# A change to a kernel

A Trainium2 kernel in raw Bass. Each change is traced through the code before it is run; then its result is given, and at the end why.

## The inputs

From the reference program:

~~~python
D_MODEL = 1024
BATCH = 1
SEQ = 256
DEPTH = 2
PLE_DIM = 256
D_FF = 2816
EPS = 1e-6
ROPE_THETA = 10000.0
RET_THETA = 10000.0
N_NORMS = 7
A_HEADS = 4
A_DK = 128
A_DV = 128
A_CHUNK = 64
B_Q_HEADS = 8
B_KV_HEADS = 2
B_HEAD_DIM = 64
B_WINDOW = 128
B_BLOCK = 128
C_HEADS = 4
C_DK = 256
C_DV = 512
C_CHUNK = 128
N_EVEN = (DEPTH + 1) // 2
N_ODD = DEPTH // 2
A_KW = A_HEADS * A_DK
A_VW = A_HEADS * A_DV
B_QW = B_Q_HEADS * B_HEAD_DIM
B_KW = B_KV_HEADS * B_HEAD_DIM
EVEN_SPLITS = [A_KW, 2 * A_KW, 2 * A_KW + A_VW, 2 * A_KW + 2 * A_VW, 2 * A_KW + 2 * A_VW + B_QW,
               2 * A_KW + 2 * A_VW + B_QW + B_KW]
EVEN_IN = 2 * A_KW + 2 * A_VW + B_QW + 2 * B_KW
EVEN_OUT = A_VW + B_QW
C_KW = C_HEADS * C_DK
C_VW = C_HEADS * C_DV
ODD_SPLITS = [C_KW, 2 * C_KW, 2 * C_KW + C_VW]
ODD_IN = 2 * C_KW + 2 * C_VW
ODD_OUT = C_VW
GRID_W = 64
CTX_LEN = 256
N_MIXERS = 3
POOL_WINDOWS = (2, 4, 8, 16)
POOL_GROUPS = 4
POOL_GW = D_MODEL // POOL_GROUPS
HEAD_DIM = 128
def setup_inputs(seed=0):
    out = dict(first_inputs(seed))
    for name, value in second_inputs(seed + 1).items():
        if name != "x":
            out[name + "_2"] = value
    return out
def setup_inputs(seed=0):
    import zlib
    import numpy as np
    out = dict(_drawn_inputs(seed))
    spreads = {}
    factors = {'hgrn_lb': 5.278,
     'ctx_2': 8.0,
     'ada_b_2': 2.848,
     'norm_g_2': 8.0,
     'pool_scale_2': 8.0,
     'attn_q_g_2': 8.0,
     'attn_k_g_2': 8.0,
     'final_g_2': 2.838}
    for name, (base, spread) in spreads.items():
        noise = np.random.default_rng([zlib.crc32(name.encode()), seed]).standard_normal(out[name].shape)
        drawn = base * np.exp(spread * noise) if base else spread * noise
        out[name] = __import__('jax').numpy.asarray(drawn.astype(out[name].dtype))
    for name, factor in factors.items():
        out[name] = (out[name] * factor).astype(out[name].dtype)
    return out
~~~

## The kernel

This version passes the check below. Parts that the changes do not touch are left out, as marked.

~~~python
from contextlib import ExitStack
import numpy as np
import concourse.bass as bass
from concourse import mybir
F32 = mybir.dt.float32
F32R = mybir.dt.float32r
I32 = mybir.dt.int32
ACT = mybir.ActivationFunctionType
ALU = mybir.AluOpType
AX_X = mybir.AxisListType.X
P = 128
D = 1024
KT = D // P
SEQ = 256
MT = SEQ // P
SLAB = 2048
NSLOT = 3
EPS = 1e-6
D_FF = 2816
FFN_STEPS = D_FF // 256
MLP_H = 4096
MLP_STEPS = MLP_H // 512
EVEN_IN = 2816
# ... lines 24 to 29 stand in the diff
def shape_tables():
    p = np.arange(P)
    t = np.zeros((P, C_END), np.float32)
    t[:, C_IDENT:C_TRI] = np.eye(P)
    same = (p[:, None] // 64) == (p[None, :] // 64)
    t[:, C_TRI:C_SUF] = same & (p[:, None] <= p[None, :])
    t[:, C_SUF:C_IND] = same & (p[:, None] > p[None, :])
    t[:, C_IND:C_SWA] = (p[:, None] // 64) == np.arange(2)[None, :]
    big = np.float32(-1e30)
    t[:, C_SWA:C_SWA + 128] = np.where(p[None, :] > p[:, None], 0, big)
    t[:, C_SWA + 128:C_INV] = np.where(p[None, :] <= p[:, None], 0, big)
# ... lines 41 to 47 stand in the diff
    col = (tok % 64).astype(np.float32)[:, None] * inv
    ax = np.stack([np.cos(row), np.cos(col), np.sin(row), np.sin(col)], 1).reshape(MT, P, 128)
    t[:, C_AX:C_END] = ax.transpose(1, 0, 2).reshape(P, 256)
    lg = np.log1p(-np.exp2(-5.0 - np.arange(4)))
    diff = (p[None, :] - p[:, None]).astype(np.float64)
    same_c = np.where(diff[None] >= 0, np.exp(np.maximum(diff, 0)[None] * lg[:, None, None]), 0)
    cross = np.exp((diff + 128)[None] * lg[:, None, None])
    decay = np.stack([same_c, cross], 1) * 256 ** -0.5
    decay = np.ascontiguousarray(decay.transpose(2, 0, 1, 3).reshape(P, 1024).astype(np.float32))
    cnt = []
    for win in (2, 4, 8, 16):
        lo = np.clip(tok - win // 2, 0, SEQ)
        hi = np.clip(tok + win - win // 2, 0, SEQ)
        cnt.append(1.0 / (hi - lo))
    pool = np.broadcast_to(np.stack(cnt).reshape(1, 1024), (P, 1024)).astype(np.float32)
    return t, decay, np.ascontiguousarray(pool)
class Ring:
# ... lines 65 to 69 left out
    def take(self):
        self.next += 1
        return self.back(1)
# ... lines 73 to 75 left out
    def loop(self, eng, n, per, body):
        for i in range(n):
            body(i)
def build(nc, T, out):
    with ExitStack() as ctx:
        def sb(name, shape, dt=F32):
            return ctx.enter_context(nc.sbuf_tensor(name, shape, dt))
        sems = {}
        def S(name):
            if name not in sems:
                sems[name] = ctx.enter_context(nc.semaphore(name))
            return sems[name]
        raw = sb("raw", [P, NSLOT, SLAB])
        w_hi = sb("w_hi", [P, NSLOT, SLAB], F32R)
        w_lo = sb("w_lo", [P, NSLOT, SLAB], F32R)
        h_lat = sb("h_lat", [P, MT, D])
        h_ctx = sb("h_ctx", [P, MT, D])
        xt_hi = sb("xt_hi", [P, KT, SEQ], F32R)
# ... lines 94 to 100 stand in the diff
        table = sb("table", [P, 1024])
        const = sb("const", [P, C_END])
        norm_t = sb("norm_t", [P, 2 * N_NORMS * KT])
        adab_t = sb("adab_t", [P, 2 * ADA_T])
        vec_t = sb("vec_t", [P, 56])
        ada_t = sb("ada_t", [P, 2 * ADA_T, 2])
        mod = sb("mod", [P, 2, 2, 2, KT])
        rope_cos = sb("rope_cos", [P, MT, 160])
        rope_sin = sb("rope_sin", [P, MT, 160])
        ssq = sb("ssq", [P, 4, MT])
        rstd = sb("rstd", [P, 4, MT])
        ssq_h = sb("ssq_h", [P, 32])
        rstd_h = sb("rstd_h", [P, 32])
        minus_half = sb("minus_half", [P, 32])
        zeros = sb("zeros", [P, 512], mybir.dt.bfloat16)
        pos_i = sb("pos_i", [P, MT], I32)
        small = sb("small", [P, 256])
        ps = ctx.enter_context(nc.psum_tensor("ps", [P, 8, 512], F32))
        ident = const[:, C_IDENT:C_TRI]
# ... lines 120 to 123 left out
        def region(a, *shape):
            n = int(np.prod(shape))
            names = "abcde"[:len(shape)]
            spec = f"p ({' '.join(names)}) -> p {' '.join(names)}"
            return arena[:, a:a + n].rearrange(spec, **dict(zip(names, shape)))
        def cut(ap, *shape):
            names = "abcde"[:len(shape)]
            spec = f"p ({' '.join(names)}) -> p {' '.join(names)}"
            return ap.rearrange(spec, **dict(zip(names, shape)))
# ... lines 133 to 137 left out
        def rows(w):
            return w.rearrange("(k p) n -> p k n", p=P)
        def dst(slot, k):
            return raw[:, slot, :].rearrange("p (k n) -> p k n", k=k)
        def halves(src, k):
            return [(src[:, i * k // 2:(i + 1) * k // 2, :],
                     lambda s, i=i: dst(s, k)[:, i * k // 2:(i + 1) * k // 2, :]) for i in range(2)]
        def ffn_up(l, which, half, j):
            w = T[f"ffn{which}_w_in"][l].rearrange("(k p) (u n) -> p k u n", p=P, u=2)
            return [(w[:, 4 * half:4 * half + 4, u, bass.ds(j * 256, 256)],
                     lambda s, u=u: raw[:, s, :].rearrange("p (k u n) -> p k u n", k=4, u=2)[:, :, u, :])
                    for u in range(2)]
        def wide(w, k0):
            return halves(rows(w)[:, bass.ds(k0, 2), :], 2)
        def block4(w, half, col):
            return halves(rows(w)[:, 4 * half:4 * half + 4, bass.ds(col, 512)], 4)
# ... lines 154 to 160 stand in the diff
        sg = region(1024, MT, 512)
        p_in = region(2048, MT, 256)
        gate_s = region(4096, MT, D)
        z_s = region(6144, MT, D)
# ... lines 165 to 178 left out
        lb_in = cut(table[:], 2, 512)
# ... lines 180 to 185 left out
        qTo = cut(tmp[:], 8, SEQ)
# ... lines 187 to 190 left out
        t_buf = cut(tmp[:], KT, SEQ)
        dec = small[:, 0:16]
        mx = small[:, 16:32]
        nm = small[:, 32:48]
        es = small[:, 48:64]
        sm = small[:, 64:80]
# ... lines 197 to 203 stand in the diff
        xn_ctx = region(4224, MT, D)
        out_t = region(4224, MT, D)
        relu_s = region(13312, MT, 512)
        PAD = 8
        A = region(6272, KT, SEQ + 2 * PAD)
        B = region(8448, KT, SEQ + 2 * PAD)
        C = region(10624, 6, SEQ + 2 * PAD)
        pool_w = region(12288, KT, 256)
        pooled = (region(1024, KT, SEQ), region(4224, KT, SEQ))
        inv_cnt = cut(table[:], 4, SEQ)
# ... lines 214 to 222 left out
        qT_a = cut(tmp[:], 8, SEQ)
# ... lines 224 to 226 left out
        qk_g = cut(table[:, 0:256], 2, P)
# ... lines 228 to 235 left out
        def ada_of(l, part, v):
            return ada_t[:, l * ADA_T + part * KT:l * ADA_T + (part + 1) * KT, v]
        block = ctx.enter_context(nc.Block())
        @block.sync
        def _(sp):
            sp.dma_start(h_lat[:], T["x"][0].rearrange("(m p) d -> p m d", p=P)).then_inc(S("x_in"), 16)
            sp.dma_start(const[:], T["const_tab"]).then_inc(S("const_in"), 16)
            a = tmp[:, 0:384].rearrange("p (j n) -> p j n", j=3)
            sp.dma_start(a[0:112, 0, :], T["norm_g"].rearrange("l n (k c) -> (l n k) c", c=P)).then_inc(S("vec_in"), 16)
            sp.dma_start(a[0:96, 1, :], T["ada_b_2"].rearrange("l (k c) -> (l k) c", c=P)).then_inc(S("vec_in"), 16)
            sp.dma_start(a[0:32, 2, :], T["norm_g_2"].rearrange("l n (k c) -> (l n k) c", c=P)).then_inc(S("vec_in"), 16)
            sp.dma_start(a[32:40, 2, :], T["c_2"].rearrange("b (k c) -> (b k) c", c=P)).then_inc(S("vec_in"), 16)
            sp.dma_start(a[40:48, 2, :], T["c_ctx_2"].rearrange("(k c) -> k c", c=P)).then_inc(S("vec_in"), 16)
            sp.dma_start(a[48:56, 2, :], T["pool_scale_2"].rearrange("b (k c) -> (b k) c", c=P)).then_inc(S("vec_in"), 16)
            sp.dma_start(pos_i[:], T["positions"][0].rearrange("(m p) -> p m", p=P),
                         allow_slow_non_contiguous=True).then_inc(S("pos_in"), 16)
            ring = Ring()
            def load(what):
                slot, uses = ring.take()
                if not isinstance(uses, int) or uses > 1:
# ... lines 256 to 274 stand in the diff
                for col, width in EVEN_CHUNKS:
                    if width == 256:
                        load(tall(w, col))
                    else:
                        load(block4(w, 0, col))
                        load(block4(w, 1, col))
                for j in range(4):
                    load(wide(T["even_w_out"][0], 2 * j))
            def ple(l):
                load(wide(T["ple_w_proj"][l], 0))
                for j in range(4):
                    load(wide(T["ple_w_gate"][l], 2 * j))
            def odd():
                def chunk(c, _):
                    for half in range(2):
                        load(block4(T["odd_w_in"][0], half, c * 512))
                ring.pairs(sp, ODD_IN // 512, chunk)
                for j in range(8):
                    load(wide(T["odd_w_out"][0], 2 * j))
            def mlp(l):
                w1, w2 = T["mlp_w1_2"][l], T["mlp_w2_2"][l]
                def step(i):
                    load(block4(w1, 0, (i + 1) * 512))
                    load(block4(w1, 1, (i + 1) * 512))
                    load(wide(w2, 4 * i))
                    load(wide(w2, 4 * i + 2))
                load(block4(w1, 0, 0))
                load(block4(w1, 1, 0))
# ... lines 303 to 316 stand in the diff
            for c in (0, 1, 2, 3, 2, 3):
                for half in range(2):
                    load(block4(T["attn_w_qkv_2"][0], half, 512 * c))
            for j in range(4):
                load(wide(T["attn_w_o_2"][0], 2 * j))
            mlp(1)
            for m in range(MT):
                sp.wait_ge(S("out_ready"), m + 1)
                sp.dma_start(out[0, m * P:(m + 1) * P], out_t[:, m]).then_inc(S("stored"), 16)
            sp.wait_ge(S("stored"), 32)
        @block.tensor
        def _(pe):
            ring = Ring()
            n = {k: 0 for k in ("xt", "epi", "pj", "ada", "gain", "xn", "mlp")}
            def three(dst, a_hi, a_lo, slot, c0, width, start, stop):
                hi, lo = w_hi[:, slot, c0:c0 + width], w_lo[:, slot, c0:c0 + width]
                pe.matmul(dst, a_hi, hi, start=start, stop=False)
                pe.matmul(dst, a_hi, lo, start=False, stop=False)
                return pe.matmul(dst, a_lo, hi, start=False, stop=stop)
            def slab(slot, uses, half):
                pe.wait_ge(S(f"lo{slot}"), 2 * uses - 1 + half)
            def turn(dst, src, to=ident):
                k = src.shape[0]
                return pe.transpose(dst, src, to[0:k, 0:k])
            def xt_fill(src, order=(0, 1, 2, 3), of_h=False):
                for b in order:
                    if of_h and n["epi"] and b % 2 == 0:
                        pe.wait_ge(S("h_upd"), 4 * n["epi"] - 2 + b)
                    if b == 3 and n["ada"]:
                        pe.wait_ge(S("ada_cols"), n["ada"])
# ... lines 347 to 352 left out
            def up(out0, sig0, wait_xt=False):
                for half in range(2):
                    slot, uses = ring.take()
                    if wait_xt:
                        pe.wait_ge(S("xt_ready"), n["xt"] - 2 + 2 * half)
                    for quarter in range(2):
# ... lines 359 to 367 left out
                        last.then_inc(S(f"used{slot}"), 1)
            def add_rows(a_hi, a_lo, k0, first, final, out0=0, sig0="acc0"):
                slot, uses = ring.take()
                for k in range(2):
                    slab(slot, uses, k)
# ... lines 373 to 379 left out
                    last.then_inc(S(f"used{slot}"), 1)
# ... lines 381 to 386 left out
            def hidden(tag, j, tiles):
                pe.wait_ge(S(tag + "h1"), 2 * j + 2)
                for b in range(tiles // 2):
                    for k in range(2):
                        for m in range(MT):
# ... lines 392 to 441 stand in the diff
                    pe.wait_ge(S("pj_dve"), n["pj"] + c - 1)
                up(4 + 2 * (c % 2), "pj0", wait_xt)
            pe.wait_ge(S("const_in"), 16)
            pe.wait_ge(S("vec_in"), 96)
# ... lines 446 to 451 left out
            ffn(0)
            acc_is_free()
            xt_fill(h_lat, of_h=True)
            for c, (_, width) in enumerate(EVEN_CHUNKS):
# ... lines 456 to 458 left out
                slot, uses = ring.take()
                for half in range(2):
                    slab(slot, uses, half)
                    for m in range(MT):
                        for k in range(4 * half, 4 * half + 4):
                            last = three(ps[:, 6 + m, 0:256], xt_hi[:, k, m * P:(m + 1) * P],
                                         xt_lo[:, k, m * P:(m + 1) * P], slot, k * 256, 256, k == 0, k == KT - 1)
                        if half == 1 and m == 0:
                            last.then_inc(S("pj0"), 1)
                    last.then_inc(S(f"used{slot}"), 1)
# ... lines 469 to 656 left out
            def mlp(xn):
                base = MLP_STEPS * n["mlp"]
# ... lines 659 to 665 left out
                def down(i, final):
                    pe.wait_ge(S("m_ht"), base + i + 1)
                    add_rows(ht_hi, ht_lo, 0, False, False)
                    add_rows(ht_hi, ht_lo, 2, False, final)
                def step(i):
                    hidden("m_", base + i, 4)
                    up(4, "m_up0")
                    down(i, False)
# ... lines 674 to 689 left out
            for v in range(2):
# ... lines 691 to 693 left out
                pe.wait_ge(S("pool_w_in"), 16)
                pe.wait_ge(S("pooled"), v + 1)
                for m in range(MT):
# ... lines 697 to 700 left out
                    last.then_inc(S("acc0" if m == 0 else "pool_y"), 1)
# ... lines 702 to 727 left out
            for v, (src, c0) in enumerate(((YCK, 0), (YQK, 1024))):
                for g in range(4):
                    for m in range(MT):
                        c = c0 + g * P
                        at = (g % 2) * SEQ + m * P
# ... lines 733 to 777 left out
        def _(act):
            ring = Ring()
            n = {k: 0 for k in ("xt", "sq", "epi", "pj", "gain", "mlp")}
            def split():
                slot, uses = ring.take()
                act.wait_ge(S(f"raw{slot}"), 32 * uses)
                for half in range(2):
                    if not isinstance(uses, int) or uses > 1:
                        act.wait_ge(S(f"used{slot}"), 2 * uses - 3 + half)
                    c = slice(half * 1024, half * 1024 + 1024)
                    act.activation(w_hi[:, slot, c], raw[:, slot, c], ACT.Copy).then_inc(S(f"hi{slot}"), 1)
            def xt_turn(scale=None, bias=None, order=(0, 1, 2, 3)):
                for b in order:
                    act.wait_ge(S("xt_ps"), n["xt"] + 1)
                    n["xt"] += 1
                    if scale is None:
                        last = act.activation(t_buf[:, 2 * b:2 * b + 2, :], cut(bank(4 + b), 2, SEQ), ACT.Copy)
                    else:
                        for k in range(2):
                            kt = 2 * b + k
                            last = act.activation(t_buf[:, kt, :], ps[:, 4 + b, k * SEQ:(k + 1) * SEQ], ACT.Identity,
                                                  bias=0.0 if bias is None else bias[:, kt:kt + 1],
# ... lines 800 to 808 left out
            def wait_used(k):
                slot, uses = ring.back(k)
                act.wait_ge(S(f"used{slot}"), 2 * uses)
            def acc_when_done(m):
                if m == 0:
                    act.wait_ge(S("acc0"), n["epi"] + 1)
                else:
                    wait_used(3)
                return acc(m)
# ... lines 818 to 827 stand in the diff
                if run == 0:
                    split()
                    split()
                split()
                squares(lambda m: h_lat[:, m, :])
                def swish(j, k_back):
                    for m in range(MT):
                        if m == 0:
                            act.wait_ge(S("f_up0"), j + 1)
                        else:
                            wait_used(k_back)
                        act.activation(sg[:, m, 0:256], ps[:, 4 + m, 0:256], ACT.Silu,
                                       scale=rstd[:, k, m:m + 1]).then_inc(S("f_sg"), 1)
# ... lines 841 to 864 stand in the diff
            act.wait_ge(S("vec_set"), 3)
            act.activation(small[:, 0:16], vec_t[:, 32:48], ACT.Silu).then_inc(S("silu_c"), 1)
            ffn(0)
            act.wait_ge(S("rope_ang"), 1)
# ... lines 869 to 875 left out
            for c, (col, width) in enumerate(EVEN_CHUNKS):
# ... lines 877 to 879 left out
                act.activation(Ye[:, 0, col:col + width], ps[:, 4 + 2 * (c % 2), 0:width], ACT.Copy,
# ... lines 881 to 883 left out
            for b in range(2):
                act.wait_ge(S("e_qk_ps"), b + 1)
                act.activation(qT[:, 2 * b:2 * b + 2, :], cut(bank(b), 2, SEQ), ACT.Copy).then_inc(S("e_qT"), 1)
# ... lines 887 to 900 left out
            for b in range(0, 6, 2):
                act.wait_ge(S("e_pT"), b + 1)
                act.activation(PT[:, b, :], bank(b), ACT.Copy).then_inc(S("e_PTa"), 1)
# ... lines 904 to 911 left out
            for b in range(2):
                act.wait_ge(S("e_qks_ps"), b + 1)
                act.activation(qsT[:, 2 * b:2 * b + 2, :], cut(bank(b), 2, SEQ), ACT.Copy).then_inc(S("e_qsT"), 1)
# ... lines 915 to 921 left out
            def ple(l):
                act.wait_ge(S("pt_ps"), l + 1)
                act.activation(ht_hi[:, 0:2, :], cut(bank(0), 2, SEQ), ACT.Copy).then_inc(S("pt_hi"), 1)
# ... lines 925 to 927 left out
                for m in range(MT):
                    if m == 0:
                        act.wait_ge(S("acc0"), n["epi"] + 1)
# ... lines 931 to 958 left out
            for m in range(MT):
                for b in range(2):
                    act.wait_ge(S("o_qk_ps"), 4 * m + b + 1)
                    act.activation(qTo[:, 4 * b:4 * b + 4, m * P:(m + 1) * P],
                                   cut(bank(4 * (1 - m) + b), 4, P), ACT.Copy).then_inc(S("o_qT"), 1)
# ... lines 964 to 980 left out
            def norm(h, epilogues, xn):
                act.wait_ge(S("h_upd"), 4 * epilogues)
# ... lines 983 to 985 left out
                act.activation(xn[:, 0, :], h[:, 0, :], ACT.Copy, scale=rstd[:, k, 0:1]).then_inc(S("xn_act"), 1)
            def gain_copy():
                n["gain"] += 1
                act.wait_ge(S("gain_ps"), n["gain"])
                act.activation(gain[:], acc(0), ACT.Copy).then_inc(S("gain_set"), 1)
            def mlp(l, v, ahead=None, last=False):
                base = MLP_STEPS * n["mlp"]
# ... lines 993 to 998 left out
                def turned(j):
                    act.wait_ge(S("m_ht_ps"), 2 * j + 2)
                    act.activation(ht_hi[:], cut(ps[:, 6:8, :].rearrange("p b n -> p (b n)"), 4, SEQ),
                                   ACT.Copy).then_inc(S("m_ht_hi"), 1)
# ... lines 1003 to 1009 left out
                def step(i):
                    turned(base + i)
                    split()
                    split()
                    relu(base + i + 1, 3)
                    split()
                    split()
# ... lines 1017 to 1049 left out
            for c in range(6):
# ... lines 1051 to 1061 left out
                act.activation(to[c], bank(4 + 2 * (c % 2)), ACT.Copy).then_inc(S("pj_act"), 1)
                split()
            n["pj"] += 6
            for b in range(2):
                act.wait_ge(S("a_q_ps"), b + 1)
                act.activation(qT_a[:, 2 * b:2 * b + 2, :], cut(bank(b), 2, SEQ), ACT.Copy).then_inc(S("a_qT"), 1)
            act.wait_ge(S("a_k_ps"), 1)
            act.activation(kT_a[:, 0], cut(ps[:, 4:6, :].rearrange("p b n -> p (b n)"), 4, SEQ),
                           ACT.Copy).then_inc(S("a_kT"), 1)
# ... lines 1071 to 1076 left out
            def turned_weights(b):
                for j in (0, 2):
                    act.wait_ge(S("a_pT"), 4 * b + j + 1)
                    act.activation(PT_a[:, b % 2, j], cut(bank(4 * (b % 2) + j), 4, P),
                                   ACT.Copy).then_inc(S("a_PTa"), 1)
# ... lines 1082 to 1094 left out
        def _(dve):
            ring = Ring()
            n = {k: 0 for k in ("xt", "sq", "epi", "pj", "ple", "step", "gain", "mlp")}
            TT = dve.tensor_tensor
            def step(ins):
                n["step"] += 1
                ins.then_inc(S("dve_step"), 1)
                dve.wait_ge(S("dve_step"), n["step"])
            def split():
                slot, uses = ring.take()
                for half in range(2):
                    c = slice(half * 1024, half * 1024 + 1024)
                    dve.wait_ge(S(f"hi{slot}"), 2 * uses - 1 + half)
                    TT(w_lo[:, slot, c], raw[:, slot, c], w_hi[:, slot, c].bitcast(F32),
                       ALU.subtract).then_inc(S(f"lo{slot}"), 1)
            def xt_split(order=(0, 1, 2, 3)):
                for b in order:
# ... lines 1112 to 1115 left out
                    TT(xt_lo[:, kk, :], t_buf[:, kk, :], xt_hi[:, kk, :].bitcast(F32),
                       ALU.subtract).then_inc(S("xt_ready"), 1)
            def epilogue(src, scaled=True, target=None):
                target = h_lat if target is None else target
# ... lines 1120 to 1123 left out
                for half in range(2):
                    c = slice(512 * half, 512 * half + 512)
                    for m in range(MT):
                        ins = dve.scalar_tensor_tensor(cut(tmp[:], 2, MT, 512)[:, half, m], src(m)[:, c], rstd[:, k, m:m + 1],
# ... lines 1128 to 1132 left out
                    if scaled:
                        dve.wait_ge(S("acc_free"), 4 * n["epi"] + 2 * half + 2)
                    else:
                        dve.wait_ge(S("z_used"), 4 * n["ple"] + 2 * half + 2)
                    for m in range(MT):
# ... lines 1138 to 1149 stand in the diff
                    split()
                    split()
                split()
                n["sq"] += 1
                def gated(j):
                    for m in range(MT):
                        dve.wait_ge(S("f_sg"), 2 * j + m + 1)
                        dve.scalar_tensor_tensor(h1[:, m, 0:256], ps[:, 4 + m, 256:512], rstd[:, k, m:m + 1],
                                                 sg[:, m, 0:256], ALU.mult, ALU.mult).then_inc(S("f_h1"), 1)
                def ht_low(j):
# ... lines 1160 to 1196 stand in the diff
            k = n["sq"] % 4
            n["sq"] += 1
            def rope_even():
                dve.wait_ge(S("pj_act"), n["pj"] + 2)
# ... lines 1201 to 1209 left out
                TT(rot[:, :, :, 0, :], rot[:, :, :, 0, :], r1, ALU.subtract)
# ... lines 1211 to 1214 left out
            for c, (col, width) in enumerate(EVEN_CHUNKS):
# ... lines 1216 to 1219 left out
                slot, uses = ring.back(3)
                dve.wait_ge(S(f"used{slot}"), 2 * uses)
# ... lines 1222 to 1230 left out
            TT(lb_in, lb_in, over(top, 1, 2), ALU.subtract).then_inc(S("e_lb_in"), 1)
            dve.wait_ge(S("e_qk_ps"), 3)
            dve.tensor_copy(kT, cut(bank(2), 2, SEQ)).then_inc(S("e_kT"), 1)
# ... lines 1234 to 1248 left out
            TT(cut(es, 2, 8), cut(nm, 2, 8), sinks, ALU.add).then_inc(S("e_mx"), 1)
# ... lines 1250 to 1276 left out
            for b in range(2):
                dve.wait_ge(S("e_qks_ps"), 3 + b)
                dve.tensor_copy(ksT[:, 2 * b:2 * b + 2, :], cut(bank(2 + b), 2, SEQ)).then_inc(S("e_ksT"), 1)
# ... lines 1280 to 1310 left out
            def ple(l):
                dve.wait_ge(S("pt_hi"), l + 1)
                TT(ht_lo[:, 0:2, :], cut(bank(0), 2, SEQ), ht_hi[:, 0:2, :].bitcast(F32),
                   ALU.subtract).then_inc(S("pt_ready"), 1)
# ... lines 1315 to 1333 left out
            def odd_chunk(c, b):
                split()
                slot, uses = ring.back(3)
                dve.wait_ge(S(f"used{slot}"), 2 * uses)
# ... lines 1338 to 1357 left out
            for m in range(MT):
                for b in range(2):
                    dve.wait_ge(S("o_qk_ps"), 4 * m + b + 3)
                    dve.tensor_copy(kTo[:, 4 * b:4 * b + 4, m * P:(m + 1) * P],
                                    cut(bank(4 * (1 - m) + 2 + b), 4, P)).then_inc(S("o_kT"), 1)
            dve.wait_ge(S("table_in"), 16)
            for h in range(4):
                dve.wait_ge(S("o_sc"), h + 1)
                w = table[:, h * 256:(h + 1) * 256]
                TT(att_o[:, h, 0:2, :], cut(ps[:, h, 0:256], 2, P), cut(w, 2, P), ALU.mult)
# ... lines 1368 to 1377 left out
                    TT(y, y, o_t[:, m, :], ALU.mult).then_inc(S("o_y"), 1)
            for part in range(2):
                xt_split()
                for _ in range(3 if part == 0 else 4):
                    split()
            epilogue(acc)
            ffn(3)
            step(TT(ada_t[:], ada_t[:], adab_t[:].unsqueeze(2).to_broadcast([P, 2 * ADA_T, 2]), ALU.add))
            for l in range(2):
                for j in range(2):
                    c = l * ADA_T + (3 * j + 1) * KT
                    g = vec_t[:, (2 * l + j) * KT:(2 * l + j + 1) * KT].unsqueeze(2).to_broadcast([P, KT, 2])
                    dve.scalar_tensor_tensor(mod[:, l, j].rearrange("p v k -> p k v"), ada_t[:, c:c + KT, :], 1.0, g,
                                             ALU.add, ALU.mult)
            gate = ada_t[:, 2 * KT:3 * KT, :]
            step(TT(gate, gate, vec_t[:, 48:56].unsqueeze(2).to_broadcast([P, KT, 2]), ALU.mult))
            ple(1)
            def xn_tile1(h, epilogues, xn):
                dve.wait_ge(S("h_upd"), 4 * epilogues)
# ... lines 1397 to 1400 left out
            def gain_diag(g):
# ... lines 1402 to 1406 left out
                TT(diag, over(ident, 1, KT), g.unsqueeze(2).to_broadcast([P, KT, P]), ALU.mult).then_inc(S("diag"), 1)
            def last_slab(k):
                slot, uses = ring.back(k)
                return f"used{slot}", 2 * uses
            def gated_add(h, gains, done):
                dve.wait_ge(S("gain_set"), gains)
                dve.wait_ge(S("acc0"), n["epi"] + 1)
                for half in range(2):
# ... lines 1415 to 1420 left out
                    dve.wait_ge(S("acc_free"), 4 * n["epi"] + 2 * half + 2)
                    for m in range(MT):
                        TT(h[:, m, c], h[:, m, c], cut(tmp[:], 2, MT, 512)[:, half, m], ALU.add).then_inc(S("h_upd"), 1)
                n["epi"] += 1
            def mlp(l, v, h, ahead=None, last=False):
                base = MLP_STEPS * n["mlp"]
# ... lines 1427 to 1436 left out
                def ht_low(j):
                    dve.wait_ge(S("m_ht_hi"), j + 1)
                    TT(ht_lo[:], cut(ps[:, 6:8, :].rearrange("p b n -> p (b n)"), 4, SEQ), ht_hi[:].bitcast(F32),
                       ALU.subtract).then_inc(S("m_ht"), 1)
                def step(i):
                    ht_low(base + i)
                    split()
                    split()
                    squared_relu(base + i + 1)
                    split()
                    split()
# ... lines 1448 to 1460 left out
            def pool_sums(v):
# ... lines 1462 to 1471 left out
                TT(out_v, out_v, A[:, :, PAD:PAD + SEQ], ALU.subtract).then_inc(S("pooled"), 1)
# ... lines 1473 to 1517 left out
            for c in range(6):
# ... lines 1519 to 1527 left out
                slot, uses = ring.back(3)
                dve.wait_ge(S(f"used{slot}"), 2 * uses)
# ... lines 1530 to 1532 left out
            for b in range(2, 4):
                dve.wait_ge(S("a_q_ps"), b + 1)
                dve.tensor_copy(qT_a[:, 2 * b:2 * b + 2, :], cut(bank(b), 2, SEQ)).then_inc(S("a_qT"), 1)
            dve.wait_ge(S("a_k_ps"), 2)
            dve.tensor_copy(kT_a[:, 1], cut(ps[:, 6:8, :].rearrange("p b n -> p (b n)"), 4, SEQ)).then_inc(S("a_kT"), 1)
# ... lines 1538 to 1543 left out
            def turned_weights(b):
                for j in (1, 3):
                    dve.wait_ge(S("a_pT"), 4 * b + j + 1)
                    dve.tensor_copy(PT_a[:, b % 2, j], cut(bank(4 * (b % 2) + j), 4, P)).then_inc(S("a_PTd"), 1)
# ... lines 1548 to 1572 left out
        def _(pool):
            n = {k: 0 for k in ("sq", "epi", "step")}
            def step(ins):
                n["step"] += 1
                ins.then_inc(S("pool_step"), 1)
                pool.wait_ge(S("pool_step"), n["step"])
# ... lines 1579 to 1588 left out
                pool.tensor_tensor(rstd_h[:, cols], rstd_h[:, cols], minus_half[:, cols],
                                   ALU.pow).then_inc(S("rstd_h"), 1)
            def load_gain(l, j):
                if n["epi"]:
                    pool.wait_ge(S("h_upd"), 4 * n["epi"])
# ... lines 1594 to 1600 stand in the diff
                               T["attn_sinks"][0].rearrange("(p o) -> o p", o=2)[o].partition_broadcast(P),
                               allow_slow_non_contiguous=True).then_inc(S("sink_in"), 16)
            pool.dma_start(onorm_b, T["hgrn_onorm_g"][0].partition_broadcast(P)).then_inc(S("onorm_in"), 16)
            pool.dma_start(table[:], T["hgrn_lb"].rearrange("r d -> (r d)").partition_broadcast(P)).then_inc(S("lb_in"), 16)
# ... lines 1605 to 1612 left out
            for m in range(MT):
                step(pool.tensor_scalar(ang[:, m, :], const[:, C_INV:C_SEL], posf[:, m:m + 1], None, ALU.mult))
            magic = 12582912.0
            two_pi = (6.28125, 0.0019350051879882812, 3.01991598e-07)
            for quarter, dst in ((0.25, rope_cos), (0.0, rope_sin)):
# ... lines 1618 to 1620 left out
                for j, c in enumerate(two_pi):
                    step(pool.tensor_scalar(part, turns, c, None, ALU.mult))
                    step(pool.tensor_tensor(dst[:], ang[:] if j == 0 else dst[:], part, ALU.subtract))
# ... lines 1624 to 1633 left out
            head_scale(slice(0, 8), 128)
            token_scale()
            pool.dma_start(p_in, T["p"][0, 0].rearrange("(m p) d -> p m d", p=P)).then_inc(S("p_in"), 16)
            pool.dma_start(table[:], T["decay_tab"]).then_inc(S("table_in"), 16)
# ... lines 1638 to 1646 left out
            pool.dma_start(gn_o, T["ret_onorm_g"][0].partition_broadcast(P)).then_inc(S("gn_in"), 16)
            for h in range(4):
                pool.wait_ge(S("o_ssq"), 2 * (h + 1))
                head_scale(slice(8 + 2 * h, 10 + 2 * h), 512)
            token_scale()
            pool.dma_start(p_in, T["p"][1, 0].rearrange("(m p) d -> p m d", p=P)).then_inc(S("p_in"), 16)
            load_gain(1, 5)
            token_scale()
            pool.dma_start(pool_w, T["pool_w_2"][0].rearrange("g (k p) n -> p (g k) n", p=P)).then_inc(S("pool_w_in"), 16)
            pool.dma_start(table[:], T["pool_tab"]).then_inc(S("pool_tab_in"), 16)
            pool.memset(ones, 1.0).then_inc(S("ones_set"), 1)
            after_ffn(1, 6)
            token_scale(0.5)
            pool.wait_ge(S("h_upd"), 4 * 8)
            pool.memset(A[:, :, 0:PAD], 0.0)
            pool.memset(A[:, :, PAD + SEQ:], 0.0).then_inc(S("pads"), 1)
            for _ in range(4):
                token_scale()
            pool.wait_ge(S("pooled"), 2)
            pool.dma_start(qk_g[:, 0], T["attn_q_g_2"][0].partition_broadcast(P)).then_inc(S("qk_g_in"), 16)
            pool.dma_start(qk_g[:, 1], T["attn_k_g_2"][0].partition_broadcast(P)).then_inc(S("qk_g_in"), 16)
# ... lines 1668 to 1670 left out
            head_scale(slice(8, 32), 128)
            pool.wait_ge(S("ssq_h"), 3)
            head_scale(slice(0, 8), 128)
            pool.wait_ge(S("a_kc"), 1)
            pool.dma_start(final_g, T["final_g_2"].partition_broadcast(P)).then_inc(S("final_g_in"), 16)
            token_scale()
            token_scale()
INPUTS = ("x", "p", "positions", "norm_g", "ffn1_w_in", "ffn1_w_out", "ffn2_w_in", "ffn2_w_out", "ple_w_proj",
          "ple_w_gate", "even_w_in", "even_w_out", "hgrn_lb", "hgrn_onorm_g", "attn_sinks", "odd_w_in", "odd_w_out",
          "ret_onorm_g", "c_2", "ctx_2", "c_ctx_2", "ada_w_2", "ada_b_2", "norm_g_2", "mlp_w1_2", "mlp_w2_2",
          "pool_w_2", "pool_scale_2", "attn_w_qkv_2", "attn_w_o_2", "attn_q_g_2", "attn_k_g_2", "final_g_2")
# ... lines 1682 to 1687 left out
    arrays.update(const_tab=const_tab, decay_tab=decay_tab, pool_tab=pool_tab)
# ... lines 1689 to 1694 left out
~~~

## The check

Each version is built for the chip and then run in the instruction-level simulator with its race detector on. The run must end, and the outputs must be finite and agree with the reference within bounds. A version can fail by a data race, a semaphore race, a deadlock, NaN or inf, wrong values, a read of memory that it has not written, or a refusal by the build. The simulator fills memory that was never written with NaN and refuses most reads of bytes that still belong to an earlier tile.

## Change 1, to the kernel above

~~~diff
--- before.py
+++ after.py
@@ -24,6 +24,7 @@
 ODD_IN = 6144
 ADA_W = 6 * D
 ADA_T = ADA_W // P
+ADA_STEPS = 12
 N_NORMS = 7
 C_IDENT, C_TRI, C_SUF, C_IND, C_SWA, C_INV, C_SEL, C_AX, C_END = np.cumsum(
     [0, 128, 128, 128, 2, 256, 160, 2, 256]).tolist()
@@ -41,7 +42,7 @@
     inv_b = np.float32(10000.0) ** (-np.arange(0, 64, 2, dtype=np.float32) / np.float32(64))
     inv_c = np.float32(10000.0) ** (-np.linspace(0.0, 1.0, 128, dtype=np.float32))
     t[:, C_INV:C_SEL] = np.concatenate([inv_b, inv_c])[None]
-    t[0:4, C_SEL:C_AX] = np.array([[1, 0], [0, 1], [1, 0], [0, 1]])
+    t[:, C_SEL:C_AX] = (p[:, None] % 32) == np.arange(2)[None, :]
     tok = np.arange(SEQ)
     inv = np.float32(10000.0) ** (-np.arange(0, 64, 2, dtype=np.float32) / np.float32(64))
     row = (tok // 64).astype(np.float32)[:, None] * inv
@@ -94,7 +95,7 @@
         xt_lo = sb("xt_lo", [P, KT, SEQ], F32R)
         ht_hi = sb("ht_hi", [P, 4, SEQ], F32R)
         ht_lo = sb("ht_lo", [P, 4, SEQ], F32R)
-        s4 = sb("s4", [P, KT, P], F32R)
+        s32 = sb("s32", [P, KT, 32])
         arena = sb("arena", [P, 15360])
         tmp = sb("tmp", [P, 2048])
         gain = sb("gain", [P, D])
@@ -154,7 +155,8 @@
         def tall(w, col):
             return halves(rows(w)[:, :, bass.ds(col, 256)], 8)
         def ada_slab(run, i):
-            return tall(T["ada_w_2"][run // 2], (run % 2) * 12 * 256 + i * 256)
+            w = rows(T["ada_w_2"][run // 2])
+            return w[:, :, bass.ds((run % 2) * 12 * 256 + i * 256, 256)]
         EVEN_CHUNKS = ((2048, 512), (2560, 256), (0, 512), (512, 512), (1024, 512), (1536, 512))
         junk = arena[:, 14336:15360]
         h1 = region(0, MT, 512)
@@ -197,7 +199,8 @@
         rd = small[:, 80:96]
         sink_b = small[:, 96:104]
         onorm_b = small[:, 128:256]
-        ada_rows = sb("ada_rows", [4, 256])
+        ada_rows = region(5120, ADA_STEPS, 256)
+        ada_raw = region(10240, 2, KT, 256)
         xn_lat = region(1024, MT, D)
         ones = arena[:, 3072:3200]
         diag = region(3200, KT, P)
@@ -256,19 +259,28 @@
                     sp.wait_ge(S(f"lo{slot}"), 2 * (uses - 1))
                 for src, view in what:
                     sp.dma_start(view(slot), src).then_inc(S(f"raw{slot}"), 16)
-            def ffn(run):
+            def ada_load(run, i):
+                g = ADA_STEPS * run + i
+                if g >= 2:
+                    sp.wait_ge(S("ada_prod"), g - 1)
+                w = ada_slab(run, i)
+                for half in range(2):
+                    k = slice(4 * half, 4 * half + 4)
+                    sp.dma_start(ada_raw[:, g % 2, k, :], w[:, k, :]).then_inc(S(f"ada_in{g % 2}"), 16)
+            def ffn(run, epilogues):
                 l, which = run // 2, run % 2 + 1
                 wo = T[f"ffn{which}_w_out"][l]
-                def step(i):
+                load(ffn_up(l, which, 0, 0))
+                load(ffn_up(l, which, 1, 0))
+                if epilogues:
+                    sp.wait_ge(S("acc0"), epilogues)
+                ada_load(run, 0)
+                for i in range(FFN_STEPS - 1):
                     load(ffn_up(l, which, 0, i + 1))
                     load(ffn_up(l, which, 1, i + 1))
                     load(wide(wo, 2 * i))
-                    load(ada_slab(run, i + 1))
-                load(ffn_up(l, which, 0, 0))
-                load(ffn_up(l, which, 1, 0))
-                load(ada_slab(run, 0))
-                ring.loop(sp, FFN_STEPS - 1, 4, step)
-                load(ada_slab(run, FFN_STEPS))
+                    ada_load(run, i + 1)
+                ada_load(run, FFN_STEPS)
                 load(wide(wo, 2 * FFN_STEPS - 2))
             def even():
                 w = T["even_w_in"][0]
@@ -303,14 +315,14 @@
                 ring.loop(sp, MLP_STEPS - 1, 4, step)
                 load(wide(w2, 4 * MLP_STEPS - 4))
                 load(wide(w2, 4 * MLP_STEPS - 2))
-            ffn(0)
+            ffn(0, 0)
             sp.dma_start(h_ctx[:], T["ctx_2"][0].rearrange("(m p) d -> p m d", p=P)).then_inc(S("ctx_in"), 16)
             even()
-            ffn(1)
+            ffn(1, 2)
             ple(0)
-            ffn(2)
+            ffn(2, 4)
             odd()
-            ffn(3)
+            ffn(3, 6)
             ple(1)
             mlp(0)
             mlp(0)
@@ -392,50 +404,46 @@
                             c = (2 * b + k) * P
                             last = turn(ps[:, 6 + b, k * SEQ + m * P:k * SEQ + (m + 1) * P], h1[:, m, c:c + P])
                     last.then_inc(S(tag + "ht_ps"), 1)
-            def ada_product(j):
-                if not isinstance(j, int) or j > 0:
-                    pe.wait_ge(S("ada_cols"), j)
-                slot, uses = ring.take()
+            def ada_product(g):
+                if g:
+                    pe.wait_ge(S("ada_row"), g)
+                pe.wait_ge(S(f"ada_in{g % 2}"), 32 * (g // 2 + 1))
                 for k in range(KT):
-                    if k % 4 == 0:
-                        slab(slot, uses, k // 4)
-                    for w in (w_hi, w_lo):
-                        last = pe.matmul(ps[:, 7, 0:256], s4[:, k, :], w[:, slot, k * 256:(k + 1) * 256],
-                                         start=k == 0 and w is w_hi, stop=k == KT - 1 and w is w_lo)
-                    if k % 4 == 3:
-                        last.then_inc(S(f"used{slot}"), 1)
-            def ada_turn(j):
-                pe.wait_ge(S("ada_row"), j + 1)
-                for t in range(2):
-                    last = pe.matmul(ps[:, 7, 256 + 2 * t:258 + 2 * t], ada_rows[0:4, t * P:(t + 1) * P],
-                                     const[0:4, C_SEL:C_AX], start=True, stop=True)
+                    q = 32 * (k % 4)
+                    last = pe.matmul(ps[q:q + 32, 7, 0:256], s32[:, k, :], ada_raw[:, g % 2, k, :],
+                                     start=k < 4, stop=k >= 4, tile_position=(0, q))
+                last.then_inc(S("ada_prod"), 1)
+            def ada_turns(run):
+                pe.wait_ge(S("ada_row"), ADA_STEPS * (run + 1))
+                for i in range(ADA_STEPS):
+                    for t in range(2):
+                        c = 2 * (2 * i + t)
+                        last = pe.matmul(ps[:, 7, c:c + 2], ada_rows[:, i, t * P:(t + 1) * P],
+                                         const[:, C_SEL:C_AX], start=True, stop=True)
                 last.then_inc(S("ada_ps"), 1)
             def ffn(run):
                 base = FFN_STEPS * run
-                ada = (FFN_STEPS + 1) * run
+                ada = ADA_STEPS * run
                 acc_is_free()
                 clear(0)
                 xt_fill(h_lat, of_h=True)
                 up(4, "f_up0", wait_xt=True)
                 if run == 0:
-                    pe.wait_ge(S("s4_set"), 2)
+                    pe.wait_ge(S("s_set"), 1)
                 ada_product(ada)
-                def step(i):
+                for i in range(FFN_STEPS - 1):
                     hidden("f_", base + i, 2)
                     up(4, "f_up0")
-                    ada_turn(ada + i)
+                    ada_product(ada + i + 1)
                     pe.wait_ge(S("f_ht"), base + i + 1)
                     add_rows(ht_hi, ht_lo, 0, False, False)
-                    ada_product(ada + i + 1)
-                ring.loop(pe, FFN_STEPS - 1, 4, step)
                 hidden("f_", base + FFN_STEPS - 1, 2)
-                ada_turn(ada + FFN_STEPS - 1)
                 ada_product(ada + FFN_STEPS)
                 pe.wait_ge(S("f_ht"), base + FFN_STEPS)
                 add_rows(ht_hi, ht_lo, 0, False, True)
-                ada_turn(ada + FFN_STEPS)
+                ada_turns(run)
                 n["epi"] += 1
-                n["ada"] += FFN_STEPS + 1
+                n["ada"] += 1
             def chunk(c, wait_xt=False):
                 if c >= 2:
                     pe.wait_ge(S("pj_act"), n["pj"] + c - 1)
@@ -818,10 +826,12 @@
             def gain_of(l, j):
                 c = (l * N_NORMS + j) * KT
                 return norm_t[:, c:c + KT]
-            def ada_row():
-                act.activation(ada_rows[:, :], ps[0:4, 7, 0:256], ACT.Copy).then_inc(S("ada_row"), 1)
+            def ada_row(g):
+                act.wait_ge(S("ada_prod"), g + 1)
+                act.activation(ada_rows[:, g % ADA_STEPS, :], ps[:, 7, 0:256], ACT.Copy).then_inc(S("ada_row"), 1)
             def ffn(run):
                 base = FFN_STEPS * run
+                ada = ADA_STEPS * run
                 l = run // 2
                 k = n["sq"] % 4
                 xt_turn(gain_of(l, 4 * (run % 2)))
@@ -841,24 +851,19 @@
                 def turned(j):
                     act.wait_ge(S("f_ht_ps"), j + 1)
                     act.activation(ht_hi[:, 0:2, :], cut(bank(6), 2, SEQ), ACT.Copy).then_inc(S("f_ht_hi"), 1)
-                    wait_used(3)
-                    ada_row()
                 act.wait_ge(S("rstd"), n["sq"])
                 swish(base, 2)
                 split()
-                split()
-                def step(i):
+                ada_row(ada)
+                for i in range(FFN_STEPS - 1):
                     turned(base + i)
                     split()
                     split()
                     swish(base + i + 1, 3)
                     split()
-                    split()
-                ring.loop(act, FFN_STEPS - 1, 4, step)
+                    ada_row(ada + i + 1)
                 turned(base + FFN_STEPS - 1)
-                split()
-                wait_used(3)
-                ada_row()
+                ada_row(ada + FFN_STEPS)
                 split()
                 squares(acc_when_done)
                 n["epi"] += 1
@@ -1138,12 +1143,12 @@
                         TT(target[:, m, c], target[:, m, c], cut(tmp[:], 2, MT, 512)[:, half, m],
                            ALU.add).then_inc(S("h_upd"), 1)
                 n["epi"] += 1
-            def ada_cols(at):
-                dst = ada_t[:, bass.ds(at, 2), :] if not isinstance(at, int) else ada_t[:, at:at + 2, :]
-                dve.tensor_copy(dst, cut(ps[:, 7, 256:260], 2, 2)).then_inc(S("ada_cols"), 1)
+            def ada_cols(run):
+                dve.wait_ge(S("ada_ps"), run + 1)
+                dve.tensor_copy(ada_t[:, 2 * ADA_STEPS * run:2 * ADA_STEPS * (run + 1), :],
+                                cut(ps[:, 7, 0:4 * ADA_STEPS], 2 * ADA_STEPS, 2)).then_inc(S("ada_cols"), 1)
             def ffn(run):
                 base = FFN_STEPS * run
-                ada = (FFN_STEPS + 1) * run
                 k = n["sq"] % 4
                 xt_split()
                 if run == 0:
@@ -1160,37 +1165,26 @@
                     dve.wait_ge(S("f_ht_hi"), j + 1)
                     TT(ht_lo[:, 0:2, :], cut(bank(6), 2, SEQ), ht_hi[:, 0:2, :].bitcast(F32),
                        ALU.subtract).then_inc(S("f_ht"), 1)
-                def step(i):
+                gated(base)
+                split()
+                for i in range(FFN_STEPS - 1):
                     ht_low(base + i)
                     split()
-                    dve.wait_ge(S("ada_ps"), ada + i + 1)
-                    ada_cols(2 * ada + 2 * i)
                     split()
                     gated(base + i + 1)
                     split()
-                    split()
-                gated(base)
-                split()
-                split()
-                ring.loop(dve, FFN_STEPS - 1, 4, step)
                 ht_low(base + FFN_STEPS - 1)
-                dve.wait_ge(S("ada_ps"), ada + FFN_STEPS)
-                ada_cols(2 * (ada + FFN_STEPS - 1))
-                split()
-                split()
-                dve.wait_ge(S("ada_ps"), ada + FFN_STEPS + 1)
-                ada_cols(2 * (ada + FFN_STEPS))
+                split()
                 epilogue(acc)
+                ada_cols(run)
             dve.memset(zeros[:], 0.0).then_inc(S("zeros_set"), 1)
             for j, (dst, w) in enumerate(((norm_t, 112), (adab_t, 96), (vec_t, 56))):
                 dve.wait_ge(S("vec_ps"), j + 1)
                 dve.tensor_copy(dst[:], ps[:, j, 0:w]).then_inc(S("vec_set"), 1)
             dve.wait_ge(S("silu_c"), 1)
-            dve.wait_ge(S("s4_zero"), 1)
+            dve.wait_ge(S("s_zero"), 1)
             sil = small[:, 0:16].rearrange("p (v k) -> p k v", v=2)
-            dve.tensor_copy(s4[:, :, 0:2], sil).then_inc(S("s4_set"), 1)
-            dve.wait_ge(S("s4_set"), 1)
-            TT(s4[:, :, 2:4], sil, s4[:, :, 0:2].bitcast(F32), ALU.subtract).then_inc(S("s4_set"), 1)
+            dve.tensor_copy(s32[:, :, 0:2], sil).then_inc(S("s_set"), 1)
             ffn(0)
             xt_split()
             split()
@@ -1594,7 +1588,7 @@
                 n["epi"] += 1
                 pool.dma_start(gain[:], T["norm_g"][l, j].partition_broadcast(P)).then_inc(S("gain_in"), 16)
             step(pool.memset(minus_half[:], -0.5))
-            pool.memset(s4[:].bitcast(F32), 0.0).then_inc(S("s4_zero"), 1)
+            pool.memset(s32[:], 0.0).then_inc(S("s_zero"), 1)
             load_gain(0, 1)
             for o in range(2):
                 pool.dma_start(sink_b[:, 4 * o:4 * o + 4],
~~~

### Trace

1. Hunks in diff order.
 - `ADA_STEPS = 12`.
 - `C_SEL` becomes a 128-row selector.
 - `s4` (F32R, KT x 128) becomes `s32` (F32, KT x 32).
 - `ada_slab` returns one view.
 - `ada_rows` moves to arena 5120; `ada_raw = region(10240, 2, KT, 256)` is new.
 - SP: `ada_load` with `ada_in0/1` and `ada_prod`; `ffn(run, epilogues)` waits on `acc0`; calls become 0, 2, 4, 6.
 - PE: `ada_product` into four quadrants of bank 7, `ada_turns` once per run, and `n["ada"]` counts runs.
 - ACT: `ada_row(g)`, with one fewer split per step.
 - DVE: `ada_cols(run)` after the epilogue, fewer splits, `s_set`.
 - Pool: memset of `s32`, `s_zero`.

2. Ring counts. SP in one ffn now loads 2 + 3*10 + 1 = 33 slabs. PE takes 2 + 10*(2+1) + 1 = 33. ACT in run 0 splits 3 + 1 + 30 + 1 = 35, which is 33 plus two prefetched for `even`. The old count was 47 against 45, so the prefetch of two is unchanged. DVE splits 3 + 1 + 30 + 1 = 35. The counts agree.

3. Does `wait_used` still name the right slab? Number the loads 1, 2 (up 0), 3, 4 (up 1), 5 (down 0), 6, 7 (up 2). `swish(base, 2)` runs after three takes, and back(2) is load 2, the second half of up 0. In trip 0, after splits 5 and 6, `swish(base + 1, 3)` reads back(3) = load 4, the second half of up 1. At the end 35 takes give back(3) = load 33, the last down slab. Right in all three places.

4. Can the new waits cycle? PE trip 0: hidden(0), up 1 (needs lo of 3 and 4; split 4 came before), `ada_product(1)` (needs `ada_row` 1, issued by ACT after split 4), then `f_ht`. ACT trip 0: turned(0), splits 5 and 6 (used of 2 and 3), swish(1), split 7 (used of 4), `ada_row(1)` (`ada_prod` 2, from PE before `f_ht`). `ada_load(2)` waits `ada_prod` >= 1, product 0. Last trip: product 11 waits `ada_row` 11, which ACT gave in trip 9; `ada_row(11)` follows turned(10); `ada_turns` waits 12. No cycle.

5. `ada_in` counting. Loads g of one parity each add 32. Load g is issued only after product g-2, so a wait for 32*(g//2+1) cannot be met by a later load. For g = 37 it waits 32*19 = 608, and loads 1, 3, ..., 37 are 19 loads. Correct.

6. The PSUM arithmetic. Product k goes to `ps[q:q + 32, 7, 0:256]` with `q = 32 * (k % 4)`; k and k+4 share a quadrant, with start on k < 4. The Trainium skill's PSUM page says a `first_mm` clears bits over the bank and only the quadrants written, so the four groups do not disturb each other. Stationary is [128, 32], moving [128, 256], column tile (0, q) matches the output start at 0/32/64/96. Rows q+2 to q+31 come from zeros of `s32`. The selector `p % 32 == v` then sums the four quadrants. All twelve turns fill columns 0 to 47, and `cut(..., 24, 2)` reads 48. The values are right.

7. Bank 7 reuse. Product g waits `ada_row` g, the turns wait for row 12, and the next `xt_fill` at b == 3 waits `ada_cols` >= `n["ada"]`, now the run count, which `ada_cols` raises once per run. At the start of a run, `up(..., wait_xt=True)` waits all `xt_ready` before product 0. This closes.

8. `s32` is zeroed by Pool (`s_zero`), then columns 0:2 by DVE after waiting on it, and PE waits `s_set` 1. All its bytes are written before the read. Closed.

9. Space. `s4` was 4096 bytes per partition and `s32` is 1024, and `ada_rows` left its own allocation. Usage shrinks.

10. Arena ranges. `ada_rows` covers 5120 to 8192, `ada_raw` 10240 + 4096 = 14336. Inside ffn, `h1` is 0 to 1024, `sg` 1024 to 2048, and `junk` starts at 14336. These are disjoint. `gate_s` (4096 to 6144) and `z_s` (6144 to 8192) belong to `ple`, between ffns. SP's `acc0` waits: epilogues before run 1 are ffn 0 and even = 2; before run 2 four; before run 3 six. That guards the first ada loads against the previous phase. The arena places of several even and odd buffers are in omitted lines and are not judged.

11. What else writes 10240 to 14336 during an ffn? `pool_w = region(12288, KT, 256)` covers 12288 to 14336. Slot 1 of `ada_raw` starts at 10240 + 8*256 = 12288 and ends at 14336: the same bytes exactly. When is `pool_w` loaded? The Pool stream reads:
 - `load_gain(1, 5)`, which waits `h_upd` for the odd epilogue (six epilogues, 24);
 - `token_scale()`;
 - `pool.dma_start(pool_w, ...)`;
 - `after_ffn(1, 6)`.
 Gain (1, 5) is the post gain of run 3, whose input gain is index 4, so the `token_scale` between is the input scale of run 3, fed by ACT's `squares` of `h_lat` at its start. The `pool_w` DMA is therefore issued near the start of ffn(3).

12. Does anything order it against the ada loads? Run 3 has g = 36 to 47. Odd g = 37, 39, ..., 47 go to slot 1 from SP, each guarded only by `ada_prod` g-1, the ring and run 3's earlier `acc0` >= 6. SP never waits on `pool_w_in`; only PE's later pool stage does. Pool's stream between `load_gain(1, 5)` and the DMA shows no wait on `ada_prod` 48, and cannot reasonably hold one inside `token_scale`, because ffn(3)'s first swish needs that `rstd` before the products can advance. So the `pool_w` write is unordered with SP's DMA writes to the same bytes and with PE's reads of them in products 37 to 47. The DMA page says that DMAs are ordered only by a completion semaphore wait. Before the change nothing of ffn(3) used these bytes.

13. Consequences. Either `ada_raw` holds pool weights in some product, or the later ada loads overwrite `pool_w`, which PE reads in the pool stage. Values would also be wrong, but the overlapping unordered writes come first. Pool's `ones` at 3072 to 3200 misses both new regions, and `A` (pads from 6272) is touched only after `h_upd` 32, past ffn(3).

14. Weighing. Counts, ring, PSUM and selector hold. The fault is the `pool_w` DMA against `ada_raw[:, 1]` in ffn(3), present on every schedule because no semaphore links them. The forecast is a data race reported in the arena, with wrong values only as its consequence.

Verdict before the run: it fails with a data race (chance of passing: 4 in 100).

### Result

The version failed with a data race.

~~~text
RaceCondition: Single-core race (core 0)
WRITE(arena) without proper synchronization with prior op WRITE(arena) that updates ada_in1 to 592, but this WRITE only waited on ada_in1 >= 576. Both are SDMA packets (numbered per (queue, engine) ring, over the whole run, in the order their producers registered them): prior is packets on HWDGE queue of SP (qSPDynamicHW) engines 0,1,2,3,4,5,6,7,8,9,10,11,12,13,14,15 (#396 on engine 0); current is packets on SWDGE queue 0 (qPoolDynamic) engines 0,1,2,3,4,5,6,7,8,9,10,11,12,13,14,15 (#15 on engine 0): different DMA queues, and nothing but a waited semaphore orders packets across queues. Remedy: [cut]
Prior Instruction I-640 :  SP DMACopy wait:S[ada_prod]>=36 out=[dt.float32@arena_set+12288:[[15360, 128], [256, 4], [1, 256]]] in=[dt.float32@ada_w_2_dram_set+6294784:[[6144, 128], [786432, 4], [1, 256]]] queue=qSPDynamicHW mode=Copy oob_is_err=True cce_op=AluOpType.bypass single_packet=False ant_dge_precooked=True  update:S[ada_in1]+=16
Current Instruction I-16275 :  PL DMACopy out=[dt.float32@arena_set+12288:[[15360, 128], [256, 8], [1, 256]]] in=[dt.float32@pool_w_2_dram_set:[[256, 128], [32768, 8], [1, 256]]] queue=qPoolDynamic mode=Copy oob_is_err=True cce_op=AluOpType.bypass single_packet=False ant_dge_precooked=False  update:S[pool_w_in]+=16
~~~

## Trying a fix

Steps 11 to 13 found this fault: I-640 is load 37 into `ada_raw[:, 1]`, arena 12288; I-16275 is Pool's `pool_w` DMA there, ordered only to `ada_in1` 576 against 592. The `pool_w` DMA must follow the last product; Pool's `h_upd` wait for 32 supplies that.

~~~diff
--- before.py
+++ after.py
@@ -1647,5 +1647,4 @@
             load_gain(1, 5)
             token_scale()
-            pool.dma_start(pool_w, T["pool_w_2"][0].rearrange("g (k p) n -> p (g k) n", p=P)).then_inc(S("pool_w_in"), 16)
             pool.dma_start(table[:], T["pool_tab"]).then_inc(S("pool_tab_in"), 16)
             pool.memset(ones, 1.0).then_inc(S("ones_set"), 1)
@@ -1653,4 +1652,5 @@
             token_scale(0.5)
             pool.wait_ge(S("h_upd"), 4 * 8)
+            pool.dma_start(pool_w, T["pool_w_2"][0].rearrange("g (k p) n -> p (g k) n", p=P)).then_inc(S("pool_w_in"), 16)
             pool.memset(A[:, :, 0:PAD], 0.0)
             pool.memset(A[:, :, PAD + SEQ:], 0.0).then_inc(S("pads"), 1)
~~~

`h_upd` 32 closes the eighth epilogue, that of `ple(1)`, which depends on tensor work after product 47 and therefore on all ada loads. PE still waits for `pool_w_in`, and none of the eight epilogues needs it, so no cycle appears. No count or space changes. The remaining risk is a left-out user of 12288 to 14336 between `ple(1)` and the pool stage, or a later race that this one hid. Chance of passing: 86 in 100.

The patched version failed with a data race.

~~~text
RaceCondition: Single-core race (core 0)
READ(ada_t) without proper synchronization with prior op WRITE(ada_t) which is DVE instruction #777, but this READ is only synchronized with DVE instructions through #774.
Prior Instruction I-15134 : DVE TensorCopy wait:S[ada_ps]>=4 out=[dt.float32@ada_t_set+144:[[192, 128], [1, 48]]] in=[dt.float32@ps_set+3584:[[4096, 128], [1, 48]]]  update:S[ada_cols]++1
Current Instruction I-15135 : DVE TensorTensor out=[dt.float32@ada_t_set:[[192, 128], [1, 192]]] in=[dt.float32@ada_t_set:[[192, 128], [1, 192]], dt.float32@adab_t_set:[[96, 128], [1, 96], [0, 2]]] op=AluOpType.add  update:S[dve_step]++1
~~~

### A second try, on top of the first

The run shows the first fault gone: the message no longer names `pool_w`, and a race on `ada_t` that it hid now shows. DVE #777, I-15134, is the copy in `ada_cols(3)`, which waits `ada_ps` 4 and writes 48 floats from offset 144. I-15135, the bias add after `ffn(3)`, reads all 192 floats but is synchronized only through #774. The change moved `ada_cols(run)` behind `epilogue(acc)`, so the epilogue and its waits no longer stand between the last copy and this read; program order on one engine does not complete the write. A repair can make DVE wait for the fourth increment of `ada_cols`. The wait belongs before the add, the printed DVE read of those columns that directly follows; the copies of runs 0 to 2 are covered by the same count.

~~~diff
--- before.py
+++ after.py
@@ -1377,4 +1377,5 @@
             epilogue(acc)
             ffn(3)
+            dve.wait_ge(S("ada_cols"), 4)
             step(TT(ada_t[:], ada_t[:], adab_t[:].unsqueeze(2).to_broadcast([P, 2 * ADA_T, 2]), ALU.add))
             for l in range(2):
~~~

`ada_cols` rises once per run, so 4 is reached only when the copy of run 3 has completed, and that copy precedes the wait on DVE and depends only on `ada_ps`. No cycle or new count arises. The bias add then reads settled data. What remains unproved is everything after this point: the moved `pool_w` load beside left-out lines, and the values of the modulation products. Chance of passing: 86 in 100.

The patched version passed the check.

The run confirms that both reported races are gone together; the `ada_cols` wait was not run alone, and nothing ran on a chip. The patch cures the fault but orders more than needed: `pool_w` now also waits for the epilogue of `ple(1)`, where, by the printed waits, a Pool wait for `ada_prod` 48 before the DMA would do; that placement was not run. The second try says that the run before it showed the first fault gone. That run stopped at the bias add, which on DVE precedes `ple(1)`, so `h_upd` had not reached 32 and the moved `pool_w` load had not been issued; only the last run tests it. The second forecast's "depends only on `ada_ps`" is false: `epilogue(acc)` and its waits precede the copy.

## Why change 1 failed

The DMA page decides the first case: only a waited completion semaphore orders DMAs across queues. Before the change the ada slabs went through the ring's `raw`, so these arena bytes were not theirs. A chip is exposed too: weights for the products, or the pool weights, can be overwritten. The second fault falls under the VectorE page's rule that program order on one engine does not make a read after write safe.

The trace in hindsight. The forecast was right, by the real cause. Steps 11 and 12 decided it, and their numbers hold when recounted, as do 33 loads, 35 splits and 608.

An omission: no step tested `ada_cols(run)`, now after `epilogue(acc)`, against the next `TT` on `ada_t`; the second run reported that race, and the patched version adds a wait there. Step 10 left other arena users open, and step 12 inferred the body of `token_scale`; the first message bears the inference out. The pass gives simulator evidence against further arena races. Step 13's wrong values were not run.

To carry over. When a streaming buffer moves from a ring into a shared arena, list every region over its exact range and find the issue point of each prefetch DMA into them, not only its consumer. When a copy moves, check that a wait or an explicit drain orders each later read of its output after it, reads on the same engine included.
